# A change to a kernel

A Trainium2 kernel in Tile. Each change is traced through the code before it is run; then its result is given, and at the end why.

## The inputs

From the reference program:

~~~python
D_MODEL = 1024
BATCH = 1
SEQ = 256
DEPTH = 4
GRID_W = 64
CTX_LEN = 256
N_MIXERS = 3
N_ATTN_LAYERS = (DEPTH + 2) // N_MIXERS
N_POOL_LAYERS = (DEPTH + 1) // N_MIXERS
N_RET_LAYERS = DEPTH // N_MIXERS
ATTN_HEADS = 16
ATTN_KV_HEADS = 4
ATTN_GROUP = ATTN_HEADS // ATTN_KV_HEADS
HEAD_DIM = D_MODEL // ATTN_HEADS
WINDOW = 128
ATTN_BLOCK = 128
ROPE_BASE = 10000.0
NEG_INF = -1e30
POOL_WINDOWS = (2, 4, 8, 16)
POOL_GROUPS = len(POOL_WINDOWS)
POOL_GROUP_DIM = D_MODEL // POOL_GROUPS
RET_HEADS = 4
RET_DK = D_MODEL // RET_HEADS
RET_DV = 2 * RET_DK
RET_CHUNK = 128
RET_BWD_OFFSET = 0.5
FFN_HIDDEN = ((8 * D_MODEL + 3 * 256 - 1) // (3 * 256)) * 256
NORM_EPS = 1e-6
kernel_name = 'hybrid_interleaved_dit_block'
_drawn_inputs = setup_inputs
def setup_inputs(seed: int = 0) -> dict:
    key = jax.random.key(seed)
    ks = jax.random.split(key, 20)
    def nrm(k, shape, scale):
        return jax.random.normal(k, shape, jnp.float32) * scale
    qkv_cols = (ATTN_HEADS + 2 * ATTN_KV_HEADS) * HEAD_DIM
    ret_cols = 2 * RET_HEADS * RET_DK + 3 * RET_HEADS * RET_DV
    return {
        'x': nrm(ks[0], (BATCH, SEQ, D_MODEL), 1.0),
        'c': nrm(ks[1], (BATCH, D_MODEL), 1.0),
        'ctx': nrm(ks[2], (BATCH, CTX_LEN, D_MODEL), 1.0),
        'c_ctx': nrm(ks[3], (D_MODEL,), 1.0),
        'ada_w': nrm(ks[4], (DEPTH, D_MODEL, 6 * D_MODEL), 0.5 * D_MODEL ** -0.5),
        'ada_b': nrm(ks[5], (DEPTH, 6 * D_MODEL), 0.02),
        'norm_mix': 1.0 + nrm(ks[6], (DEPTH, D_MODEL), 0.1),
        'norm_ffn': 1.0 + nrm(ks[7], (DEPTH, D_MODEL), 0.1),
        'attn_w_qkv': nrm(ks[8], (N_ATTN_LAYERS, D_MODEL, qkv_cols), D_MODEL ** -0.5),
        'attn_w_o': nrm(ks[9], (N_ATTN_LAYERS, ATTN_HEADS * HEAD_DIM, D_MODEL), (ATTN_HEADS * HEAD_DIM) ** -0.5),
        'attn_q_norm': 1.0 + nrm(ks[10], (N_ATTN_LAYERS, HEAD_DIM), 0.1),
        'attn_k_norm': 1.0 + nrm(ks[11], (N_ATTN_LAYERS, HEAD_DIM), 0.1),
        'attn_sink': nrm(ks[12], (N_ATTN_LAYERS, ATTN_HEADS), 1.0),
        'pool_w': nrm(ks[13], (N_POOL_LAYERS, POOL_GROUPS, POOL_GROUP_DIM, POOL_GROUP_DIM), POOL_GROUP_DIM ** -0.5),
        'pool_scale': 1.0 + nrm(ks[14], (N_POOL_LAYERS, D_MODEL), 0.1),
        'ret_w_in': nrm(ks[15], (N_RET_LAYERS, D_MODEL, ret_cols), D_MODEL ** -0.5),
        'ret_w_o': nrm(ks[16], (N_RET_LAYERS, RET_HEADS * RET_DV, D_MODEL), (RET_HEADS * RET_DV) ** -0.5),
        'ffn_w_gate': nrm(ks[17], (DEPTH, D_MODEL, FFN_HIDDEN), D_MODEL ** -0.5),
        'ffn_w_up': nrm(ks[18], (DEPTH, D_MODEL, FFN_HIDDEN), D_MODEL ** -0.5),
        'ffn_w_down': nrm(ks[19], (DEPTH, FFN_HIDDEN, D_MODEL), FFN_HIDDEN ** -0.5),
    }
def setup_inputs(seed=0):
    import zlib
    import numpy as np
    out = dict(_drawn_inputs(seed))
    spreads = {}
    factors = {'attn_q_norm': 8.0, 'attn_k_norm': 8.0, 'attn_sink': 8.0}
    for name, (base, spread) in spreads.items():
        noise = np.random.default_rng([zlib.crc32(name.encode()), seed]).standard_normal(out[name].shape)
        drawn = base * np.exp(spread * noise) if base else spread * noise
        out[name] = jnp.asarray(drawn.astype(out[name].dtype))
    for name, factor in factors.items():
        out[name] = (out[name] * factor).astype(out[name].dtype)
    return out
~~~

## The kernel

This version passes the check below. Parts that the changes do not touch are left out, as marked.

~~~python
from collections import deque
from contextlib import ExitStack
import numpy as np
import concourse.bass as bass
import concourse.tile as tile
from concourse import mybir
from concourse.masks import make_identity
F32 = mybir.dt.float32
F32R = mybir.dt.float32r
BF16 = mybir.dt.bfloat16
I32 = mybir.dt.int32
AF = mybir.ActivationFunctionType
ALU = mybir.AluOpType
AX = mybir.AxisListType
P = 128
D = 1024
KT = 8
T = 256
NL = 4
HID = 2816
HC = 11
EPS = 1e-6
NT = 386
NS4 = 40
NTAIL = 2
LAT = slice(0, 256)
CTX = slice(256, 512)
STREAM = (LAT, CTX)
ADA_ORDER = (2, 0, 3, 1, 4, 5, 8, 6, 9, 7, 10, 11)
SM_ADAB, SM_NORM, SM_PSC, SM_GAIN, SM_SINK, SM_COS, SM_SIN, SM_C, SM_END = np.cumsum(
    [0, NL * 48, 2 * NL * 8, 8, 2 * 2 * 64, 2 * 16, 128, 128, 16]
).tolist()
def tb_cols(tb):
    return slice(tb * P, (tb + 1) * P)
class Builder:
    def __init__(self, ctx, tc, aps):
        self.tc, self.nc, self.a = tc, tc.nc, aps
        nc = self.nc
        pool = lambda name, **kw: ctx.enter_context(tc.tile_pool(name=name, **kw))
        self.cp = pool("const", bufs=1)
        self.s4p = pool("s4", bufs=1)
        self.scp = pool("sc", bufs=4)
        self.stp = pool("st", bufs=4)
        self.psp = pool("ps", bufs=8, space=bass.MemoryType.PSUM)
        self.s4free = deque(range(NS4))
        self.low = NS4
        self.owner = {}
        self.clock = 0.0
        self.later = []
        self.uid = 0
        self.keys = []
        self.tiles = {}
        self.rawt = {}
        self.ndma = self.nprep = self.ntake = 0
        self.la, self.ra = 3, 2
        self.pend = []
        self.adas = {}
        self.adepth = 4
        self.consts()
    def mark(self, label):
        pass
    def name(self, s):
        self.uid += 1
        return f"{s}_{self.uid}"
    def slot(self, dt=F32, shape=(P, 2, 512)):
        i = self.s4free.popleft()
        self.low = min(self.low, len(self.s4free))
        t = self.s4p.tile(list(shape), dt, tag=f"s4_{i}", name=self.name("s4"), bufs=1)
        self.owner[id(t)] = (i, t)
        return t
    def free(self, *ts):
        for t in ts:
            i, _ = self.owner.pop(id(t))
            self.s4free.append(i)
    def sc(self, dt=F32):
        return self.scp.tile([P, 512], dt, tag="sc", name=self.name("sc"), bufs=3)
    def sd(self, dt=F32):
        return self.scp.tile([P, 256], dt, tag="sd", name=self.name("sd"), bufs=6)
    def qr(self):
        return self.scp.tile([P, 256], F32, tag="qr", name=self.name("qr"), bufs=4)
    def st(self, n, tag, dt=F32, bufs=4):
        return self.stp.tile([P, n], dt, tag=tag, name=self.name(tag), bufs=bufs)
    def ps(self):
        return self.psp.tile([P, 512], F32, tag="ps", name=self.name("ps"), bufs=8)
    def mm(self, out, lhsT, rhs, start, stop):
        self.nc.tensor.matmul(out, lhsT, rhs, start=start, stop=stop, skip_group_check=True)
        n = rhs.free_size()
        self.clock += n * (0.000422 if lhsT.dtype == F32R else 0.0017)
    def tr(self, out, in_):
        self.nc.tensor.transpose(out, in_, self.ident)
        self.clock += 0.109
    def defer(self, dt, fn):
        self.later.append((self.clock + dt, fn))
    def poll(self):
        while self.later and self.later[0][0] <= self.clock:
            self.later.pop(0)[1]()
    def flush(self):
        while self.later:
            self.later.pop(0)[1]()
    def run(self, gen, n=None):
        i = 0
        while n is None or i < n:
            try:
                next(gen)
            except StopIteration:
                return False
            self.poll()
            i += 1
        return True
    def w_dma(self):
        t = self.slot(F32, (P, 1024))
        self.nc.sync.dma_start(t, self.a["wall"][self.ndma])
        self.rawt[self.ndma] = t
        self.ndma += 1
    def w_prep(self):
        i = self.nprep
        while self.ndma <= i:
            self.w_dma()
        raw = self.rawt.pop(i)
        h, lo = self.slot(F32R, (P, 1024)), self.slot(F32R, (P, 1024))
        self.nc.scalar.copy(h, raw)
        self.nc.vector.tensor_tensor(lo, raw, h.bitcast(F32), ALU.subtract)
        self.free(raw)
        self.tiles[i] = (h, lo)
        self.nprep += 1
    def w_pump(self):
        while self.nprep < min(NT, self.ntake + self.la) and len(self.s4free) > 3:
            self.w_prep()
        while self.ndma < min(NT, self.nprep + self.ra) and len(self.s4free) > 1:
            self.w_dma()
    def w_retire(self):
        for i in self.pend:
            self.free(*self.tiles.pop(i))
        self.pend = []
    def take(self, keys, hold=False):
        if not hold:
            self.w_retire()
        out = []
        for k in keys:
            b = len(self.keys)
            self.keys.append(k)
            i = b // 8
            self.ntake = i + 1
            while self.nprep <= i:
                self.w_prep()
            out.append((*self.tiles[i], b % 8))
            if b % 8 == 7:
                self.pend.append(i)
        self.w_pump()
        return out
    @staticmethod
    def blk(b, n=1):
        h, lo, p = b
        s = slice(p * P, (p + n) * P)
        return h[:, s], lo[:, s]
    def mmT(self, out, b, x, first, last):
        h, lo = self.blk(b)
        xh, xl = x
        self.mm(out, h, xh, first, False)
        self.mm(out, lo, xh, False, False)
        self.mm(out, h, xl, False, last)
    def mmR(self, out, x, w, first, last):
        xh, xl = x
        h, lo = w
        self.mm(out, xh, h, first, False)
        self.mm(out, xh, lo, False, False)
        self.mm(out, xl, h, False, last)
    def hx(self, k, cols):
        return self.h[k][:, 0, cols], self.h[k][:, 1, cols]
    def consts(self):
        nc, cp, a = self.nc, self.cp, self.a
        sm = self.small = cp.tile([P, SM_END], F32, name="small")
        nc.sync.dma_start(sm, a["small"])
        x = self.xall = cp.tile([P, KT, 512], F32, name="x")
        self.x = [x[:, k, :] for k in range(KT)]
        self.ident = cp.tile([P, P], F32, name="ident")
        make_identity(nc, self.ident)
        self.identb = cp.tile([P, P], BF16, name="identb")
        nc.vector.tensor_copy(self.identb, self.ident)
        self.maskb = cp.tile([P, 2, P], BF16, name="maskb")
        mraw = self.sd()
        nc.sync.dma_start(mraw, a["mask"])
        nc.vector.tensor_copy(self.maskb, mraw.rearrange("p (a b) -> p a b", a=2))
        self.ones = cp.tile([P, P], F32, name="ones")
        nc.gpsimd.memset(self.ones, 1.0)
        self.inv_d = cp.tile([P, 1], F32, name="inv_d")
        nc.gpsimd.memset(self.inv_d, 1.0 / D)
        self.cond = cp.tile([P, KT, 32], F32, name="cond")
        nc.gpsimd.memset(self.cond, 0.0)
        nc.scalar.activation(self.cond[:, :, 0:2], sm[:, SM_C:SM_END].rearrange("p (k c) -> p k c", c=2), AF.Silu)
        self.nsink = cp.tile([P, 32], F32, name="nsink")
        nc.vector.tensor_scalar(self.nsink, sm[:, SM_SINK:SM_COS], -1.0, None, ALU.mult)
        self.acc = [cp.tile([P, 256], F32, name=f"acc{s}") for s in range(2)]
        self.mods = {}
        self.nacc = [0, 0]
        self.dg, self.rps = {}, {}
    def newton(self, src, n, scale):
        V = self.nc.vector
        y = self.st(8, "ny")[:, :n]
        t = self.st(8, "nt")[:, :n]
        v = src
        if scale is not None:
            v = self.st(8, "nv")[:, :n]
            V.tensor_scalar(v, src, scale, EPS, ALU.mult, ALU.add)
        V.tensor_scalar(y.bitcast(I32), v.bitcast(I32), -0.5, float(0x5F3759DF), ALU.mult, ALU.add)
        for _ in range(3):
            V.scalar_tensor_tensor(t, y, -0.5, y, ALU.mult, ALU.mult)
            V.tensor_tensor(t, t, v, ALU.mult)
            V.scalar_tensor_tensor(y, t, 1.5, y, ALU.add, ALU.mult)
        return y
    def addsq(self, m, s):
        nc = self.nc
        first = self.nacc[s] == 0
        self.nacc[s] = (self.nacc[s] + 1) % KT
        xs = self.x[m][:, STREAM[s]]
        if first:
            nc.scalar.activation(self.acc[s], xs, AF.Square)
        else:
            q = self.sd()
            nc.scalar.activation(q, xs, AF.Square)
            if self.nacc[s] == 2:
                nc.vector.scalar_tensor_tensor(self.acc[s], self.acc[s], 8 * EPS, q, ALU.add, ALU.add)
            else:
                nc.vector.tensor_tensor(self.acc[s], self.acc[s], q, ALU.add)
    def norm1(self, s):
        nc = self.nc
        ps = self.ps()
        for b in range(2):
            self.mm(ps[:, b : b + 1], self.acc[s][:, tb_cols(b)], self.inv_d, True, True)
        self.clock += 0.8
        y = self.newton(ps[:, 0:2], 2, None)
        dg = self.sd()
        for b in range(2):
            nc.vector.tensor_scalar(dg[:, tb_cols(b)], self.ident, y[:, b : b + 1], None, ALU.mult)
        self.dg[s] = dg
    def norm2(self, s, A, B, ks=range(KT)):
        nc = self.nc
        if s == 0 and ks[0] == 0:
            self.h = [self.slot(F32R) for _ in range(KT)]
        if ks[0] == 0:
            ps = self.ps()
            for b in range(2):
                self.mm(ps[:, tb_cols(b)], self.ones, self.dg[s][:, tb_cols(b)], True, True)
            self.rps[s] = ps
        ps = self.rps[s]
        c = STREAM[s]
        for k in ks:
            hH, hL = self.h[k][:, 0, c], self.h[k][:, 1, c]
            xs, hf = self.sd(), self.sd()
            nc.vector.tensor_tensor(xs, self.x[k][:, c], ps[:, 0:256], ALU.mult)
            a_, b_ = A[:, k, s : s + 1], B[:, k, s : s + 1]
            nc.scalar.activation(hH, xs, AF.Identity, bias=b_, scale=a_)
            if k % 2 == 0:
                nc.vector.tensor_scalar(hf, xs, a_, b_, ALU.mult, ALU.add)
            else:
                nc.scalar.activation(hf, xs, AF.Identity, bias=b_, scale=a_)
            nc.vector.tensor_tensor(hL, hf, hH.bitcast(F32), ALU.subtract)
    def free_h(self):
        self.free(*self.h)
        self.h = None
    def boundary(self, ctail, A, B, lhead, chead, ctx=True, fill=()):
        if ctail is not None:
            self.run(ctail, 3)
        self.norm1(0)
        self.norm2(0, A, B)
        if ctail is not None:
            self.run(ctail)
        if ctx:
            self.norm1(1)
            self.norm2(1, A, B)
        self.mark(f"head.{self.uid}")
        self.run(lhead)
        if ctx:
            self.run(chead)
        for l, n in fill:
            self.run(self.ada_gen(l, n))
    def xupd(self, m, ps, s, gate, sq=False):
        c = STREAM[s]
        xs = self.x[m][:, c]
        self.nc.vector.scalar_tensor_tensor(xs, ps, gate[:, m, s : s + 1], xs, ALU.mult, ALU.add)
        if sq:
            self.addsq(m, s)
    def sec(self, l, i):
        return self.mods[l][:, i * 8 : (i + 1) * 8, :]
    def ada_state(self, l):
        if l not in self.adas:
            mod = self.cp.tile([P, 48, 2], F32, tag="mod", name=self.name("mod"), bufs=2)
            A = [self.cp.tile([P, KT, 2], F32, tag=f"A{w}", name=self.name("A"), bufs=2) for w in range(2)]
            self.mods[l] = mod
            self.mods[(l, "A", 0)], self.mods[(l, "A", 1)] = A
            self.adas[l] = {"flight": deque(), "issued": 0, "done": 0}
        return self.adas[l]
    def ada_issue(self, l, depth):
        a = self.ada_state(l)
        while a["issued"] < 48 and len(a["flight"]) < depth:
            ci, q = ADA_ORDER[a["issued"] // 4], a["issued"] % 4
            t = self.slot()
            self.nc.sync.dma_start(t, self.a["adaw"][l, ci, q].rearrange("p (k n) -> p k n", k=2))
            a["flight"].append(t)
            a["issued"] += 1
    def ada_gen(self, l, upto):
        nc, sm = self.nc, self.small
# ... lines 303 to 354 left out
    def ffn(self, l, ctail, ctx, bfill=(), fill=(), mid=None):
        nc = self.nc
        A, B, G = self.mods[(l, "A", 1)], self.sec(l, 3), self.sec(l, 5)
        cols = slice(0, 512) if ctx else LAT
# ... lines 359 to 361 left out
        def step():
            nonlocal nstep
            nstep += 1
            if nstep % 2 == 0:
                while fills and not self.run(fills[0], 1):
                    fills.pop(0)
        def wkeys(nm, j):
            return [(f"ffn_w_{nm}", l, ((k * P, P),), j * P) for k in range(KT)]
        def chunk(bg, bu, c, g):
            pg, pu = self.ps(), self.ps()
            n = c.stop - c.start
            for pt, bs in ((pg, bg), (pu, bu)):
                for k in range(KT):
                    self.mmT(pt[:, :n], bs[k], self.hx(k, c), k == 0, k == KT - 1)
                    yield
            sg = self.sc()
            nc.scalar.activation(sg[:, :n], pg[:, :n], AF.Silu)
            nc.vector.tensor_tensor(sg[:, :n], sg[:, :n], pu[:, :n], ALU.mult)
            nc.scalar.copy(g[:, 0, c], sg[:, :n])
            nc.vector.tensor_tensor(g[:, 1, c], sg[:, :n], g[:, 0, c].bitcast(F32), ALU.subtract)
        def down_part(bs, c, ps):
            n = c.stop - c.start
            for j in range(HC):
                self.mmT(ps[:, :n], bs[j], (gs[j][:, 0, c], gs[j][:, 1, c]), j == 0, j == HC - 1)
                yield
# ... lines 387 to 391 left out
                def head(c):
                    if not held:
                        self.w_retire()
                        for j in range(2):
                            held.append((self.take(wkeys("gate", j), True), self.take(wkeys("up", j), True)))
                    for j in range(2):
                        if len(gs) <= j:
                            gs.append(self.slot(F32R))
                        yield from chunk(*held[j], c, gs[j])
# ... lines 401 to 435 left out
        held = {m: self.take(dk(m), True) for m in range(KT - ntail, KT)}
        for f in fills:
            self.run(f)
        def tail(s):
            for m in range(KT - ntail, KT):
                ps = self.ps()
                yield from down_part(held[m], STREAM[s], ps)
                self.xupd(m, ps[:, 0:256], s, G, True)
            if s == 1:
                self.free(*gs)
# ... lines 446 to 474 left out
    def rope_tables(self, slot):
        nc, sm = self.nc, self.small
        V = nc.vector
# ... lines 478 to 480 left out
        for w in range(2):
            o = SM_GAIN + (slot * 2 + w) * 64
            g = self.cp.tile([P, 64], F32, tag=f"rg{w}", name=self.name("rg"), bufs=1)
            V.tensor_scalar(g, sm[:, o : o + 64], 0.125 if w == 0 else 1.0, None, ALU.mult)
            c = self.cp.tile([P, 2, 64], F32, tag=f"rc{w}", name=self.name("rc"), bufs=1)
            s = self.cp.tile([P, 2, 64], F32, tag=f"rs{w}", name=self.name("rs"), bufs=1)
# ... lines 487 to 495 left out
    def qk_prep(self, ps, tb, tabs, ss):
        nc = self.nc
        V = nc.vector
# ... lines 499 to 519 left out
    def attention(self, l, slot, ctail, need_ctx, bfill=(), fill=()):
        nc = self.nc
        V = nc.vector
        self.ada_state(l)
        A, B, G = self.mods[(l, "A", 0)], self.sec(l, 0), self.sec(l, 2)
        qtab, ktab = self.rope_tables(slot)
        KK, VT = [], []
# ... lines 527 to 532 left out
        held = []
        kr = {}
        ssk = self.st(16, "ssk", bufs=1)
        def kfin(s):
            rk = self.newton(ssk[:, s * 8 : s * 8 + 8], 8, 1.0 / 64)
            for i in range(2):
                o = kr[2 * s + i].rearrange("p (h d) -> p h d", d=64)
                V.tensor_tensor(o, o, rk[:, i * 4 : i * 4 + 4].unsqueeze(2).broadcast_to([P, 4, 64]), ALU.mult)
            self.defer(1.5, lambda: ktr(s))
# ... lines 542 to 557 left out
        def kv(tb):
            ps = self.ps()
            for k in range(KT):
                self.mmR(ps, self.hx(k, tb_cols(tb)), self.blk(held[4 * k], 4), k == 0, k == KT - 1)
                yield
            vv = VT[tb // 2][:, tb % 2, :].rearrange("p (g t d) -> p g t d", g=4, t=2)
            pv = ps[:, 256:512].rearrange("p (g d) -> p g d", g=4)
            nc.scalar.copy(vv[:, :, 0, :], pv)
            V.tensor_tensor(vv[:, :, 1, :], pv, vv[:, :, 0, :].bitcast(F32), ALU.subtract)
            kr[tb] = self.qk_prep(ps[:, 0:256], tb, ktab, ssk[:, tb * 4 : tb * 4 + 4])
            if tb % 2 == 1:
                kfin(tb // 2)
        def setup():
            if not held:
                self.w_retire()
                held.extend(self.take(kvkeys, True))
                KK.extend(self.slot(F32R) for _ in range(4))
                VT.extend(self.slot(F32R) for _ in range(2))
        def head(s):
            setup()
            for tb in (2 * s, 2 * s + 1):
                yield from kv(tb)
# ... lines 580 to 585 left out
        def step():
            while fgen and not self.run(fgen[0], 1):
                fgen.pop(0)
        tbs = range(4) if need_ctx else range(2)
        ssq = self.st(64, "ssq", bufs=1)
        rq = self.cp.tile([P, 4, 4, 4], F32, tag="rq", name=self.name("rq"), bufs=1)
        Q = {}
# ... lines 593 to 632 left out
        def fill(n):
            while n > 0 and fills:
                if self.run(fills[0], 1):
                    n -= 1
                else:
                    fills.popleft()
        Y = {}
# ... lines 640 to 726 left out
        def wo_blocks(gp, m):
            ks = []
            for hh in range(4):
                rows = tuple((((2 * gp + i) * 4 + hh) * 64, 64) for i in range(2))
                ks.append(("attn_w_o", slot, rows, m * P))
            return ks
        acols = slice(0, 512) if need_ctx else LAT
        def yx(gp, hh, c):
            h, lo = Y[gp, hh // 2]
            return h[:, hh % 2, c], lo[:, hh % 2, c]
        def wo_half0():
            for m in range(KT):
                bs = self.take(wo_blocks(0, m))
                ps = self.ps()
                n = acols.stop
                for hh in range(4):
                    self.mmT(ps[:, :n], bs[hh], yx(0, hh, acols), hh == 0, hh == 3)
                    yield
                for s in range(2 if need_ctx else 1):
                    self.xupd(m, ps[:, STREAM[s]], s, G)
            self.free(*Y[0, 0], *Y[0, 1])
# ... lines 748 to 786 left out
        def tail(s):
            c = STREAM[s]
            for m in range(KT):
                ps = self.ps()
                for hh in range(4):
                    self.mmT(ps[:, 0:256], heldo[m][hh], yx(1, hh, c), hh == 0, hh == 3)
                    yield
                self.xupd(m, ps[:, 0:256], s, G, True)
            if s == 1 or not need_ctx:
                self.free(*Y[1, 0], *Y[1, 1])
        self.run(tail(0))
        return tail(1) if need_ctx else None
    def pool_prep(self):
        nc = self.nc
        self.pm = []
        for i in range(2):
            raw = self.slot()
            nc.sync.dma_start(raw, self.a["pm"][i])
            h, lo = self.slot(F32R), self.slot(F32R)
            nc.scalar.copy(h, raw)
            nc.vector.tensor_tensor(lo, raw, h.bitcast(F32), ALU.subtract)
            self.free(raw)
            self.pm.append((h, lo))
    def pool(self, l, ctail, bfill):
        nc = self.nc
        A, B = self.mods[(l, "A", 0)], self.sec(l, 0)
        G = self.cp.tile([P, KT, 2], F32, name="pgate")
        nc.vector.tensor_tensor(
            G, self.sec(l, 2), self.small[:, SM_PSC : SM_PSC + 8].unsqueeze(2).broadcast_to([P, KT, 2]), ALU.mult
        )
        held = []
        U = {}
        def head(s):
            if not held:
                self.w_retire()
                held.extend(
                    self.take(
                        [("pool_w", g, ((kk * P, P),), c * P) for g in range(4) for kk in range(2) for c in range(2)], True
                    )
                )
            for tb in (2 * s, 2 * s + 1):
                U[tb] = (self.slot(F32R, (P, 1024)), self.slot(F32R, (P, 1024)))
                for half in range(2):
                    ps = self.ps()
                    for gg in range(2):
                        g = 2 * half + gg
                        for kk in range(2):
                            self.mmR(
                                ps[:, gg * 256 : (gg + 1) * 256], self.hx(2 * g + kk, tb_cols(tb)),
                                self.blk(held[4 * g + 2 * kk], 2), kk == 0, kk == 1,
                            )
                            yield
                    c = slice(half * 512, (half + 1) * 512)
                    uh, ul = U[tb]
                    nc.scalar.copy(uh[:, c], ps)
                    nc.vector.tensor_tensor(ul[:, c], ps, uh[:, c].bitcast(F32), ALU.subtract)
        self.mark(f"{l}.pool.bound")
        self.boundary(ctail, A, B, head(0), head(1), True, bfill)
        self.free_h()
        self.mark(f"{l}.pool.y")
        def tail(s):
            for m in range(KT):
                g, dt = m // 2, m % 2
                ps = self.ps()
                ph, pl = (z[:, g % 2, :] for z in self.pm[g // 2])
                for i in range(2):
                    u = U[2 * s + i]
                    c = slice(g * 256 + dt * P, g * 256 + (dt + 1) * P)
                    r = slice(i * 256, (i + 1) * 256)
                    self.mm(ps[:, 0:256], u[0][:, c], ph[:, r], i == 0, False)
                    self.mm(ps[:, 0:256], u[1][:, c], ph[:, r], False, False)
                    self.mm(ps[:, 0:256], u[0][:, c], pl[:, r], False, i == 1)
                    yield
                self.xupd(m, ps[:, 0:256], s, G, True)
            self.free(*U[2 * s], *U[2 * s + 1])
            if s == 1:
                self.free(*self.pm[0], *self.pm[1])
        self.run(tail(0))
        return tail(1)
    def retention(self, l, ctail, bfill=(), fill=()):
        nc = self.nc
        V = nc.vector
        A, B, G = self.mods[(l, "A", 0)], self.sec(l, 0), self.sec(l, 2)
        VV, SG, Z = {}, {}, {}
        def wide(col):
            return [("ret_w_in", 0, ((k * P, P),), col + c * P) for k in range(KT) for c in range(4)]
        def narrow(col):
            return [("ret_w_in", 0, ((k * P, P),), col) for k in range(KT)]
        def proj(held, tb, done):
            ps = self.ps()
            for k in range(KT):
                self.mmR(ps, self.hx(k, tb_cols(tb)), self.blk(held[4 * k], 4), k == 0, k == KT - 1)
                yield
            done(tb, ps)
        def vdone(hd):
            def f(tb, ps):
                t = VV[hd, tb] = self.slot(F32R)
                nc.scalar.copy(t[:, 0, :], ps)
                V.tensor_tensor(t[:, 1, :], ps, t[:, 0, :].bitcast(F32), ALU.subtract)
            return f
        def gdone(hd, w):
            def f(tb, ps):
                if tb % 2 == 0:
                    SG[hd, w, tb // 2] = self.slot()
                nc.scalar.activation(SG[hd, w, tb // 2][:, tb % 2, :], ps, AF.Silu)
            return f
        held0 = []
        def head(s):
            if not held0:
                self.w_retire()
                held0.extend(self.take(wide(2048), True))
            for tb in (2 * s, 2 * s + 1):
                yield from proj(held0, tb, vdone(0))
# ... lines 900 to 905 left out
        def step():
            while fgen and not self.run(fgen[0], 1):
                fgen.pop(0)
# ... lines 909 to 911 left out
        QK = {}
# ... lines 913 to 933 left out
        def strips(hd):
            t = self.slot()
            nc.sync.dma_start(t, self.a["strips"][hd])
            return t
        PM = {}
        FWD = {
# ... lines 940 to 943 left out
        BWD = {
# ... lines 945 to 948 left out
        def scores(hd, sts):
            qt, kt = QK[hd, 0], QK[hd, 1]
            pss = [self.ps() for _ in range(3)]
            def acc(out, kc, qc):
                for i in range(2):
                    kh, kl = kt[i][:, 0, kc], kt[i][:, 1, kc]
                    qh, ql = qt[i][:, 0, qc], qt[i][:, 1, qc]
                    self.mm(out, kh, qh, i == 0, False)
                    self.mm(out, kl, qh, False, False)
                    self.mm(out, kh, ql, False, i == 1)
# ... lines 959 to 981 left out
        def pblock(hd, w, jb, tb):
            tiles = PM[hd, w]
            if jb >= 2:
                t = tiles[jb - 2]
                c = tb_cols(tb)
            else:
                t = tiles[2]
                c = slice(jb * 256 + tb * P, jb * 256 + (tb + 1) * P)
            return t[:, 0, c], t[:, 1, c]
        KEYS = (
# ... lines 992 to 1027 left out
        def ztr(hd):
            Z[hd] = [self.slot(F32R) for _ in range(4)]
            for v in range(4):
                pt = self.ps()
                for tb in range(4):
                    self.tr(pt[:, tb_cols(tb)], SG[hd, 0, tb // 2][:, tb % 2, tb_cols(v)])
                z = Z[hd][v]
                nc.scalar.copy(z[:, 0, :], pt)
                V.tensor_tensor(z[:, 1, :], pt, z[:, 0, :].bitcast(F32), ALU.subtract)
                yield
            self.free(SG[hd, 0, 0], SG[hd, 0, 1])
        def wokeys(hd, m):
            return [("ret_w_o", 0, ((hd * 512 + v * P, P),), m * P) for v in range(4)]
        def wo(hd):
            for m in range(KT):
                bs = self.take(wokeys(hd, m))
                ps = self.ps()
                for v in range(4):
                    self.mmT(ps, bs[v], (Z[hd][v][:, 0, :], Z[hd][v][:, 1, :]), v == 0, v == 3)
                    yield
                for s in range(2):
                    self.xupd(m, ps[:, STREAM[s]], s, G)
            self.free(*Z[hd])
        for hd in range(4):
            sts = strips(hd)
# ... lines 1053 to 1062 left out
            for w in range(2):
                held = self.take(wide(4096 + w * 2048 + hd * 512))
                for tb in range(4):
                    self.run(proj(held, tb, gdone(hd, w)))
                    if w == 0 and tb == 0:
                        self.run(scores(hd, sts))
            if hd == 3:
# ... lines 1070 to 1072 left out
            self.mark(f"{l}.ret.after{hd}")
        self.free(rtab)
        while fgen:
            step()
        self.run(ztr(3))
        self.w_retire()
        held = [self.take(wokeys(3, m), True) for m in range(KT)]
        def tail(s):
            c = STREAM[s]
            for m in range(KT):
                ps = self.ps()
                for v in range(4):
                    self.mmT(ps[:, 0:256], held[m][v], (Z[3][v][:, 0, c], Z[3][v][:, 1, c]), v == 0, v == 3)
                    yield
                self.xupd(m, ps[:, 0:256], s, G, True)
            if s == 1:
                self.free(*Z[3])
        self.run(tail(0))
        return tail(1)
    def build(self):
        tail = self.attention(0, 0, None, True, (), ((0, 12),))
        tail = self.ffn(0, tail, True, ((1, 2),), ((1, 6),), self.pool_prep)
        tail = self.pool(1, tail, ((1, 10),))
        tail = self.ffn(1, tail, True, ((1, 12), (2, 1)), ((2, 4),))
        tail = self.retention(2, tail, ((2, 7),), ((2, 10),))
        tail = self.ffn(2, tail, True, ((2, 12), (3, 1)), ((3, 4),))
        tail = self.attention(3, 1, tail, False, ((3, 7),), ((3, 10),))
        self.ffn(3, tail, False, ((3, 12),))
        self.w_retire()
        assert len(self.keys) == NT * 8, len(self.keys) / 8
def build(tc, aps):
    with ExitStack() as ctx:
        b = Builder(ctx, tc, aps)
        b.build()
    return b.keys
def shape_constants():
    out = {}
    p = np.arange(128)
    t = np.arange(T, dtype=np.float32)
    nf = 16
    inv = (10000.0 ** (-np.arange(nf, dtype=np.float32) / nf)).astype(np.float32)
    row = np.floor(t / 64).astype(np.float32)
    col = (t % 64).astype(np.float32)
    ang = np.concatenate([row[:, None] * inv, col[:, None] * inv], -1).astype(np.float32)
    cos, sin = np.cos(ang), np.sin(ang)
    cos2 = np.concatenate([cos, cos], -1)
    sin2 = np.concatenate([-sin, sin], -1)
    lay = lambda z: z.reshape(2, 128, 64).transpose(1, 0, 2).reshape(128, 128)
    m = np.zeros((128, 2, 128), np.float32)
    q, j = p[:, None], p[None, :]
    m[:, 0, :][j > q] = -1e30
    m[:, 1, :][j < q] = -1e30
    rinv = (10000.0 ** (-np.linspace(0.0, 1.0, 128, dtype=np.float32))).astype(np.float32)
    rang = (rinv[:, None] * t[None, :]).astype(np.float32)
    out["cos"], out["sin"], out["mask"] = lay(cos2), lay(sin2), m.reshape(128, 256)
    out["rcos"], out["rsin"] = np.cos(rang), np.sin(rang)
    strips = np.zeros((8, 128, 512), np.float64)
    c = np.arange(512)[None, :]
    for h in range(4):
        lf = np.log1p(-(2.0 ** (-5.0 - h)))
        lb = np.log1p(-(2.0 ** (-5.5 - h)))
        df = c - p[:, None]
        db = p[:, None] + 384 - c
        strips[2 * h] = np.where(df >= 0, np.exp(np.maximum(df, 0) * lf), 0.0) / 16
        strips[2 * h + 1] = np.where(db >= 0, np.exp(np.maximum(db, 0) * lb), 0.0) / 16
    out["strips"] = strips.astype(np.float32)
    pm = np.zeros((4, T, T), np.float64)
    for g, w in enumerate((2, 4, 8, 16)):
        for i in range(T):
            lo, hi = max(i - w // 2, 0), min(i + w // 2, T)
            pm[g, lo:hi, i] = 1.0 / (hi - lo)
            pm[g, i, i] -= 1.0
    out["pm"] = pm.reshape(4, 2, 128, T).transpose(0, 2, 1, 3).reshape(4, 128, 512).astype(np.float32)
    return out
def host_layout(inp):
    con = shape_constants()
    f = lambda a: np.ascontiguousarray(a, dtype=np.float32)
    xT = np.concatenate([np.asarray(inp["x"])[0], np.asarray(inp["ctx"])[0]], 0).T
    xin = f(xT.reshape(KT, 128, 512).transpose(1, 0, 2))
    cc = np.stack([np.asarray(inp["c"])[0], np.asarray(inp["c_ctx"])], -1)
    part = lambda a: np.moveaxis(np.asarray(a).reshape(-1, 128), 1, 0)
    rep = lambda a: np.broadcast_to(np.asarray(a).reshape(1, -1), (128, np.asarray(a).size))
    gains = np.stack([np.asarray(inp["attn_q_norm"]), np.asarray(inp["attn_k_norm"])], 1)
    small = f(np.concatenate([
        part(inp["ada_b"]),
        part(inp["norm_mix"]),
# ... lines 1159 to 1162 left out
        con["cos"], con["sin"],
        cc.reshape(KT, 128, 2).transpose(1, 0, 2).reshape(128, 16),
    ], 1))
    ada = np.asarray(inp["ada_w"]).reshape(NL, 4, 2, 128, 12, 512).transpose(0, 4, 1, 3, 2, 5)
    return {
        "small": small,
        "xin": xin,
        "adaw": f(ada.reshape(NL, 12, 4, 128, 1024)),
        "pm": f(con["pm"].reshape(2, 2, 128, 512).transpose(0, 2, 1, 3)),
        "mask": f(con["mask"]),
        "rtab": f(np.concatenate([con["rcos"], con["rsin"]], 1)),
        "strips": f(con["strips"].reshape(4, 2, 128, 512).transpose(0, 2, 1, 3)),
# ... lines 1175 to 1188 left out
def kernel(**inputs):
# ... lines 1190 to 1195 left out
    aps = {n: nc.dram_tensor(n, s, F32, kind="ExternalInput").ap() for n, s in shapes.items()}
    aps["out"] = nc.dram_tensor("out_0_dram", (D, T), F32, kind="ExternalOutput").ap()
# ... lines 1198 to 1204 left out
~~~

## The check

Each version is built for the chip and then run in the instruction-level simulator with its race detector on. The run must end, and the outputs must be finite and agree with the reference within bounds. A version can fail by a data race, a semaphore race, a deadlock, NaN or inf, wrong values, a read of memory that it has not written, or a refusal by the build. The simulator fills memory that was never written with NaN and refuses most reads of bytes that still belong to an earlier tile. Tile gives a tile its slot at its first write; tiles of one tag take their slots in the order in which the code first writes them, while other ready work may be reordered; a deadlock over slots is found when the kernel is built.

## Change 1, to the kernel above

~~~diff
--- before.py
+++ after.py
@@ -1,3 +1,4 @@
+import heapq
 from collections import deque
 from contextlib import ExitStack
 import numpy as np
@@ -32,11 +33,316 @@
 ).tolist()
 def tb_cols(tb):
     return slice(tb * P, (tb + 1) * P)
+class Buf:
+    __slots__ = ("pool", "key", "shape", "dtype", "psum", "const", "real", "left", "bank", "seen")
+    def __init__(self, pool, key, shape, dtype, psum, const):
+        self.pool, self.key, self.shape, self.dtype = pool, key, shape, dtype
+        self.psum, self.const = psum, const
+        self.real = self.bank = None
+        self.left = 0
+        self.seen = False
+def _axes(side):
+    out, grp = [], None
+    for tok in side.replace("(", " ( ").replace(")", " ) ").split():
+        if tok == "(":
+            grp = []
+        elif tok == ")":
+            out.append(grp)
+            grp = None
+        elif grp is not None:
+            grp.append(tok)
+        else:
+            out.append([tok])
+    return out
+class View:
+    __slots__ = ("buf", "ops", "p0", "p1", "idx", "dtype", "_mask", "_real")
+    def __init__(self, buf, ops, p0, p1, idx, dtype):
+        self.buf, self.ops, self.p0, self.p1, self.idx, self.dtype = buf, ops, p0, p1, idx, dtype
+        self._mask = self._real = None
+    @property
+    def shape(self):
+        return (self.p1 - self.p0,) + self.idx.shape
+    def free_size(self):
+        return self.idx.size
+    def _new(self, op, idx, p0=None, p1=None, dtype=None):
+        return View(
+            self.buf, self.ops + (op,), self.p0 if p0 is None else p0, self.p1 if p1 is None else p1, idx,
+            dtype or self.dtype,
+        )
+    def __getitem__(self, key):
+        if not isinstance(key, tuple):
+            key = (key,)
+        a, b, _ = key[0].indices(self.p1 - self.p0)
+        return self._new(("get", key), self.idx[key[1:]], self.p0 + a, self.p0 + b)
+    def rearrange(self, pat, **sizes):
+        lhs, rhs = (_axes(x)[1:] for x in pat.split("->"))
+        dims, names = [], []
+        for grp, n in zip(lhs, self.idx.shape):
+            known = int(np.prod([sizes[g] for g in grp if g in sizes])) if len(grp) > 1 else 1
+            for g in grp:
+                d = n if len(grp) == 1 else sizes.get(g, n // known)
+                dims.append(d)
+                names.append(g)
+                sizes.setdefault(g, d)
+        idx = self.idx.reshape(dims)
+        order = [g for grp in rhs for g in grp]
+        idx = idx.transpose([names.index(g) for g in order])
+        idx = idx.reshape([int(np.prod([sizes[g] for g in grp])) for grp in rhs])
+        given = {k: v for k, v in sizes.items() if k in pat}
+        keep = {}
+        for grp in lhs:
+            if len(grp) > 1:
+                for g in grp[:-1]:
+                    keep[g] = given[g]
+        return self._new(("rearrange", pat, keep), idx)
+    def unsqueeze(self, ax):
+        return self._new(("unsqueeze", ax), np.expand_dims(self.idx, ax - 1))
+    def broadcast_to(self, shape):
+        return self._new(("broadcast_to", tuple(shape)), np.broadcast_to(self.idx, tuple(shape[1:])))
+    def bitcast(self, dt):
+        return self._new(("bitcast", dt), self.idx, dtype=dt)
+    def mask(self):
+        if self._mask is None:
+            if self.buf.psum:
+                self._mask = 1
+            else:
+                cols = 0
+                for g in np.unique(self.idx // 32).tolist():
+                    cols |= 1 << g
+                self._mask = 0
+                for q in range(self.p0 // 32, (self.p1 - 1) // 32 + 1):
+                    self._mask |= cols << (256 * q)
+        return self._mask
+    def real(self):
+        if self._real is None:
+            ap = self.buf.real
+            for op in self.ops:
+                if op[0] == "get":
+                    ap = ap[op[1]]
+                elif op[0] == "rearrange":
+                    ap = ap.rearrange(op[1], **op[2])
+                elif op[0] == "broadcast_to":
+                    ap = ap.broadcast_to(list(op[1]))
+                else:
+                    ap = getattr(ap, op[0])(op[1])
+            self._real = ap
+        return self._real
+class Op:
+    __slots__ = ("eng", "name", "args", "kw", "views", "succ", "npred", "ready", "cost", "prio", "bufs", "start", "lat", "opens")
+WAIT = 140
+class Recorder:
+    def __init__(self, tc):
+        self.tc = tc
+        self.ops = []
+        self.state = {}
+        self.count = {}
+        self.bias = 0
+        self.pools = {}
+        for e in ("tensor", "vector", "scalar", "gpsimd", "sync"):
+            setattr(self, e, _Eng(self, e))
+    def tile(self, pool, shape, dtype, tag, bufs=1, const=False):
+        psum = pool == "ps"
+        if psum:
+            key = None
+        else:
+            n = self.count.get((pool, tag), 0)
+            self.count[pool, tag] = n + 1
+            key = (pool, f"{tag}_{n % bufs}")
+        b = Buf(pool, key, list(shape), dtype, psum, const)
+        idx = np.arange(int(np.prod(shape[1:]))).reshape(shape[1:])
+        return View(b, (), 0, shape[0], idx, dtype)
+    def record(self, eng, name, args, kw):
+        op = Op()
+        op.eng, op.name, op.args, op.kw = eng, name, args, kw
+        op.succ, op.npred, op.ready, op.start = [], 0, 0, None
+        op.prio = len(self.ops) + self.bias
+        writes, reads = [], []
+        first = True
+        for a in args:
+            if isinstance(a, View):
+                (writes if first else reads).append(a)
+            first = False
+        for k, a in kw.items():
+            if isinstance(a, View):
+                (writes if k in ("accum_out", "out") else reads).append(a)
+        op.views = (writes, reads)
+        op.bufs = []
+        op.opens = None
+        preds = {}
+        for w, vs in ((False, reads), (True, writes)):
+            for v in vs:
+                b = v.buf
+                b.left += 1
+                op.bufs.append(b)
+                m = v.mask()
+                key = b.key if not b.psum else b
+                st = self.state.setdefault(key, [b, [], []])
+                if st[0] is not b:
+                    assert not b.seen, ("an old tile is used again", b.key, b.shape)
+                    for lst in st[1:]:
+                        for _, o in lst:
+                            preds[o] = 1
+                    st[0], st[1], st[2] = b, [], []
+                if not b.seen:
+                    b.seen = True
+                    assert w, ("a tile is read before it is written", b.key)
+                    if b.psum:
+                        op.opens = b
+                for mm, o in st[1]:
+                    if mm & m:
+                        preds[o] = 1
+                if w:
+                    for mm, o in st[2]:
+                        if mm & m:
+                            preds[o] = 1
+                    st[1] = [(x & ~m, o) for x, o in st[1] if x & ~m] + [(m, op)]
+                    st[2] = [(x & ~m, o) for x, o in st[2] if x & ~m]
+                elif not b.const:
+                    st[2].append((m, op))
+        preds.pop(op, None)
+        for o in preds:
+            o.succ.append(op)
+        op.npred = len(preds)
+        op.cost, op.lat = self.price(op)
+        self.ops.append(op)
+    def price(self, op):
+        w, r = op.views
+        e, name = op.eng, op.name
+        if e == "tensor":
+            if name == "transpose":
+                return 109, 180
+            n = r[1].free_size()
+            if r[0].dtype == F32R:
+                return max(109, n * 0.422), 180
+            if r[0].dtype == BF16:
+                return max(56, n * 0.422), 180
+            if r[0].shape[1] == 32:
+                return 229, 180
+            return max(107, n * 1.69), 180
+        if e == "sync":
+            return 60, 0
+        if e == "gpsimd":
+            return 300, WAIT
+        n = max(v.free_size() for v in w[:1] + r)
+        ptr = sum(1 for v in r if v.free_size() == 1) if n > 1 else 0
+        ps = any(v.buf.psum for v in w + r)
+        if e == "vector":
+            fast = not ps and name in ("tensor_scalar", "tensor_copy") and n > 16
+            return 69 + n * (0.52 if fast else 1.04) + 60 * ptr, WAIT
+        acc = 93 if "accum_out" in op.kw else 0
+        return (51 if ps else 93) + n * 0.833 + 93 * ptr + acc, WAIT
+    def schedule(self):
+        engs = ("tensor", "vector", "scalar", "sync", "gpsimd")
+        free = dict.fromkeys(engs, 0.0)
+        fut = {e: [] for e in engs}
+        avail = {e: [] for e in engs}
+        banks = [(0.0, i) for i in range(8)]
+        blocked = []
+        dma_free = 0.0
+        order = []
+        for op in self.ops:
+            if op.npred == 0:
+                heapq.heappush(fut[op.eng], (0.0, op.prio, id(op), op))
+        todo = len(self.ops)
+        while todo:
+            best = None
+            for e in engs:
+                if avail[e]:
+                    s = free[e]
+                elif fut[e]:
+                    s = max(free[e], fut[e][0][0])
+                else:
+                    continue
+                if best is None or s < best[0]:
+                    best = (s, e)
+            assert best is not None, "the schedule is stuck"
+            now, e = best
+            while fut[e] and fut[e][0][0] <= now:
+                _, p, i, op = heapq.heappop(fut[e])
+                heapq.heappush(avail[e], (p, i, op))
+            _, _, op = heapq.heappop(avail[e])
+            if op.opens is not None:
+                b = op.opens
+                if not banks:
+                    blocked.append(op)
+                    continue
+                if banks[0][0] > now:
+                    heapq.heappush(fut[e], (banks[0][0], op.prio, id(op), op))
+                    continue
+                b.bank = heapq.heappop(banks)[1]
+            op.start = now
+            todo -= 1
+            order.append(op)
+            end = now + op.cost
+            free[e] = end
+            done = end
+            if e == "sync":
+                size = op.views[0][0] if op.views[0] else op.views[1][0]
+                nb = size.free_size() * 4 * 128
+                t = max(now + 700, dma_free)
+                dma_free = t + nb / 358.0
+                done = dma_free + 1300
+            for b in op.bufs:
+                b.left -= 1
+                if b.psum and b.left == 0:
+                    heapq.heappush(banks, (done + 100, b.bank))
+                    for o in blocked:
+                        heapq.heappush(fut["tensor"], (done + 100, o.prio, id(o), o))
+                    blocked = []
+            for o in op.succ:
+                same = o.eng == e
+                if e == "tensor":
+                    r = end if same else end + op.lat
+                elif e == "sync":
+                    r = now + 1 if same else done
+                else:
+                    r = done + op.lat
+                if o.ready < r:
+                    o.ready = r
+                o.npred -= 1
+                if o.npred == 0:
+                    heapq.heappush(fut[o.eng], (o.ready, o.prio, id(o), o))
+        self.total = max(free.values())
+        return order
+    def emit(self, order):
+        nc = self.tc.nc
+        for op in order:
+            for v in op.views[0] + op.views[1]:
+                b = v.buf
+                if b.real is None:
+                    if b.psum:
+                        b.real = self.pools["ps"].tile(b.shape, b.dtype, tag=f"ps{b.bank}", name=self.fresh(), bufs=1)
+                    else:
+                        b.real = self.pools[b.pool].tile(b.shape, b.dtype, tag=b.key[1], name=self.fresh(), bufs=1)
+            real = lambda a: a.real() if isinstance(a, View) else a
+            args = [real(a) for a in op.args]
+            kw = {k: real(a) for k, a in op.kw.items()}
+            if op.name == "identity":
+                make_identity(nc, args[0])
+            else:
+                getattr(getattr(nc, op.eng), op.name)(*args, **kw)
+    def fresh(self):
+        self.count["names"] = self.count.get("names", 0) + 1
+        return f"t{self.count['names']}"
+class _Eng:
+    def __init__(self, rec, eng):
+        self.rec, self.eng = rec, eng
+    def __getattr__(self, name):
+        def call(*args, **kw):
+            self.rec.record(self.eng, name, args, kw)
+        return call
+class _Pool:
+    def __init__(self, rec, name):
+        self.rec, self.name = rec, name
+    def tile(self, shape, dtype, tag=None, name=None, bufs=1, const=False):
+        return self.rec.tile(self.name, shape, dtype, tag or name, bufs, const)
 class Builder:
     def __init__(self, ctx, tc, aps):
-        self.tc, self.nc, self.a = tc, tc.nc, aps
+        self.nc, self.a = Recorder(tc), aps
         nc = self.nc
-        pool = lambda name, **kw: ctx.enter_context(tc.tile_pool(name=name, **kw))
+        def pool(name, **kw):
+            nc.pools[name] = ctx.enter_context(tc.tile_pool(name=name, **kw))
+            return _Pool(nc, name)
         self.cp = pool("const", bufs=1)
         self.s4p = pool("s4", bufs=1)
         self.scp = pool("sc", bufs=4)
@@ -81,7 +387,7 @@
     def st(self, n, tag, dt=F32, bufs=4):
         return self.stp.tile([P, n], dt, tag=tag, name=self.name(tag), bufs=bufs)
     def ps(self):
-        return self.psp.tile([P, 512], F32, tag="ps", name=self.name("ps"), bufs=8)
+        return self.psp.tile([P, 512], F32, tag="ps")
     def mm(self, out, lhsT, rhs, start, stop):
         self.nc.tensor.matmul(out, lhsT, rhs, start=start, stop=stop, skip_group_check=True)
         n = rhs.free_size()
@@ -169,26 +475,26 @@
         return self.h[k][:, 0, cols], self.h[k][:, 1, cols]
     def consts(self):
         nc, cp, a = self.nc, self.cp, self.a
-        sm = self.small = cp.tile([P, SM_END], F32, name="small")
+        sm = self.small = cp.tile([P, SM_END], F32, name="small", const=True)
         nc.sync.dma_start(sm, a["small"])
         x = self.xall = cp.tile([P, KT, 512], F32, name="x")
         self.x = [x[:, k, :] for k in range(KT)]
-        self.ident = cp.tile([P, P], F32, name="ident")
-        make_identity(nc, self.ident)
-        self.identb = cp.tile([P, P], BF16, name="identb")
+        self.ident = cp.tile([P, P], F32, name="ident", const=True)
+        nc.gpsimd.identity(self.ident)
+        self.identb = cp.tile([P, P], BF16, name="identb", const=True)
         nc.vector.tensor_copy(self.identb, self.ident)
-        self.maskb = cp.tile([P, 2, P], BF16, name="maskb")
+        self.maskb = cp.tile([P, 2, P], BF16, name="maskb", const=True)
         mraw = self.sd()
         nc.sync.dma_start(mraw, a["mask"])
         nc.vector.tensor_copy(self.maskb, mraw.rearrange("p (a b) -> p a b", a=2))
-        self.ones = cp.tile([P, P], F32, name="ones")
+        self.ones = cp.tile([P, P], F32, name="ones", const=True)
         nc.gpsimd.memset(self.ones, 1.0)
-        self.inv_d = cp.tile([P, 1], F32, name="inv_d")
+        self.inv_d = cp.tile([P, 1], F32, name="inv_d", const=True)
         nc.gpsimd.memset(self.inv_d, 1.0 / D)
         self.cond = cp.tile([P, KT, 32], F32, name="cond")
         nc.gpsimd.memset(self.cond, 0.0)
         nc.scalar.activation(self.cond[:, :, 0:2], sm[:, SM_C:SM_END].rearrange("p (k c) -> p k c", c=2), AF.Silu)
-        self.nsink = cp.tile([P, 32], F32, name="nsink")
+        self.nsink = cp.tile([P, 32], F32, name="nsink", const=True)
         nc.vector.tensor_scalar(self.nsink, sm[:, SM_SINK:SM_COS], -1.0, None, ALU.mult)
         self.acc = [cp.tile([P, 256], F32, name=f"acc{s}") for s in range(2)]
         self.mods = {}
@@ -229,7 +535,7 @@
             self.mm(ps[:, b : b + 1], self.acc[s][:, tb_cols(b)], self.inv_d, True, True)
         self.clock += 0.8
         y = self.newton(ps[:, 0:2], 2, None)
-        dg = self.sd()
+        dg = self.acc[s]
         for b in range(2):
             nc.vector.tensor_scalar(dg[:, tb_cols(b)], self.ident, y[:, b : b + 1], None, ALU.mult)
         self.dg[s] = dg
@@ -1104,6 +1410,9 @@
     with ExitStack() as ctx:
         b = Builder(ctx, tc, aps)
         b.build()
+        order = b.nc.schedule()
+        with tc.manual_schedule():
+            b.nc.emit(order)
     return b.keys
 def shape_constants():
     out = {}
~~~

### Trace

1. The diff, in order.
   - `heapq` is imported.
   - `Buf`, `_axes` and `View` are added. They are symbolic tiles and access patterns, carrying an index array, a 32-element-granular mask and a lazily built real access pattern.
   - `Op` and `Recorder` are added: `tile` (key `tag_{n % bufs}`), `record` (dependences), `price`, `schedule` (eight PSUM banks) and `emit` (tags `ps{bank}` and keys, all `bufs=1`). `_Eng` and `_Pool` forward to them.
   - `Builder.__init__` makes `self.nc` a `Recorder` and wraps the pools.
   - `ps()` drops its name and `bufs=8`.
   - `consts` marks `small`, `ident`, `identb`, `maskb`, `ones`, `inv_d` and `nsink` as `const`, and identity becomes a recorded op.
   - `norm1` writes the diagonal into `self.acc[s]` instead of an `sd` tile.
   - `build` schedules, then emits under `tc.manual_schedule()`.

2. Does `View` rebuild the same access patterns? Take `sm[:, SM_C:SM_END].rearrange("p (k c) -> p k c", c=2)`. The index length is 16, `known` is 2, so k = 16 // 2 = 8 and c = 2. `keep` holds every name of a group but the last, so the real call is given k=8, which implies c=2. For `"p (g t d) -> p g t d"` with g=4, t=2 on 512 elements, known is 8, d is 64, and `keep` is g and t. `unsqueeze(2)` on shape (P, 4) expands index axis 1, giving (4, 1), and broadcasting to (4, 64) is legal. `self.x[k][:, c]` replays two gets, as the former code did on the tile. The printed patterns agree.

3. Are reads and writes classified correctly? The first positional view is the write; `out` and `accum_out` are writes, and everything else, including `bias=` and `scale=`, is a read. A store with a DRAM pattern first sets `first = False` before the SBUF view, so that view is a read. The printed calls all put the output first. Lines of `qk_prep`, `scores`, `unit`, `start` and others are left out and are not guessed at.

4. Can the dependence state lose an edge? A read takes edges from overlapping writers; a write takes edges from overlapping writers and readers, then strips the covered bits from both lists. A stripped entry already precedes the new writer, so the order stays transitive. An op reading and writing the same `xs` in `xupd` meets itself in `st[2]`; `preds.pop(op, None)` removes that. `x` has 4096 elements, hence 128 groups, below the 256-bit stride per quadrant. Coarse groups only add edges. Nothing is lost.

5. `const` tiles skip reader tracking. Would a later write then overtake a reader? `ident`, `identb`, `maskb`, `ones`, `inv_d`, `small` and `nsink` are each written once in `consts` and never reallocated. `cond` is written twice and is deliberately not const. Reads still take an edge from the writer.

6. Slot rotation. The fourth `sc` tile has n = 3 and key `sc_0`. Its first write sees `st[0] is not b`, takes edges from all remaining accesses of the first tile, and resets the state. A late use of the old tile would trip `assert not b.seen`. In `norm2` each trip takes two `sd` tiles; trip 0 uses 0 and 1, trip 3 returns to 0 and 1, and trip 7 ends there after finishing each pair inside its trip. `newton` uses `ny`, `nt`, `nv` with four slots and the printed callers consume `y` at once. For `s4_{i}`, `free` follows the last recorded use in the printed bodies. `mod` has two keys: layer 2 takes `mod_0` during layer 1's feed-forward, after layer 0 is done.

7. The diagonal in `acc[s]`. Recorded order: two matmuls read `acc[s]` against `inv_d` into `ps`; `newton` reads `ps`; `tensor_scalar` writes `acc[s][:, tb_cols(b)]`; `norm2` reads it against `ones`; a later `addsq` overwrites with `Square` when `nacc[s] == 0`. The write is after the matmul reads, by value and by edge. Could stream 1's sums be destroyed early? `boundary` runs `norm1(0)` and `norm2(0)` on `acc[0]` only, then drains `ctail`, whose `addsq` calls touch `acc[1]`, and only then `norm1(1)`. Eight squares wrap `nacc` to 0, so the next round overwrites and never adds to the diagonal. Both tiles are [P, 256] fp32, so shape and type match.

8. PSUM accumulation under reordering. A PSUM mask is always 1 and the state key is the `Buf` itself, so all writes to one bank tile stay in recorded order, and readers and later writers are ordered. In `norm1`, the groups in columns 0 and 1 both use start; the Trainium skill's PSUM page says a start clears bits over the whole bank, not data. The first group is one complete matmul, so its data survives. In `pool`, the `gg=0` group finishes before `gg=1` starts, and the WAW chain keeps that.

9. PSUM slots. `left` is counted per view while recording and decremented per view when scheduled, so a bank returns only after its last access is in `order`. An opener scheduled later is emitted later. With tag `ps{bank}` and `bufs=1`, eight tags of one 2 KiB bank make the eight banks the former pool had. Each new tile on a tag follows all accesses of the old one, so no old tile is read after its slot passes on. Two engines reading one bank get no recorder edge, but Tile still serializes same-bank pairs of two engines.

10. Can the emitted order hang? `order` receives an op only after every predecessor was appended, and bank and slot reuse obey the same sequence. It is therefore one valid serial order, and every in-order queue follows a subsequence of it; a wait always points backwards. DMA completion is not inferred from queue order: the model's `now + 1` for sync successors only affects the modelled `ready` time, while Tile makes the real waits.

11. Could `schedule` itself stop at "the schedule is stuck"? Eight open PSUM tiles would all have to await work that depends on a blocked opener, for example weights whose slots it keeps from being freed. Blocked ops are returned to `fut["tensor"]` on each bank release, and lower `prio` wins. Weights are taken in recorded order, which limits this, but the printed lines cannot replay the whole schedule. This remains a possibility only.

12. Space: the keyed tags have the same counts and sizes as before (`sd` six, `sc` three, forty `s4`), so the footprint does not grow. No new engine operand appears; identity still goes through `make_identity` with a whole tile.

13. Weighing. No certain fault was found. The riskiest new access is the diagonal written over `acc[s]`, closed by the recorded WAR edge and by `addsq` restarting with an overwrite. Residual risk is an assertion in recording or scheduling, or a method used in unseen lines that `View` lacks. The forecast is a pass.

Verdict before the run: it passes the check (chance of passing: 84 in 100).

### Result

The version deadlocked.

~~~text
DeadlockException: Deadlock detected!
Tile t3110_17117 (needed by I-17118, InstDMACopy from kernel.py::323) is waiting for a slot of tag 's4_2_0' of pool 's4' (bufs=1); all of that tag's slots are held by t3006_16479.
Tile t3102_17078 (needed by I-17079, InstTensorScalarPtr from kernel.py::323) is waiting for a slot of tag 'sd_0' of pool 'sc' (bufs=1); all of that tag's slots are held by t3092_17028.
If the tiles on a line above must be live at the same time, raise bufs= for their tag or give some of them another tag.
  line 1507, in kernel: with tile.TileContext(nc) as tc:
~~~

## Trying a fix

I-17079 waits for `sd_0`, held by `t3092_17028`; the DMA I-17118 waits for `s4_2_0`, held by `t3006_16479`. In `record`, a new tile's first write takes edges from its predecessor's accesses; then `st[0], st[1], st[2] = b, [], []` forgets them. A second write on disjoint columns overlaps nothing and gets no edge. `schedule` may put it before the old tile's last accesses; emitted so, it waits for a slot that work queued behind it must release. Likely such a partial write began the cycle, and the DMA, a whole-tile load in the printed code, is stuck behind it. Steps 4 and 6 missed this. Every access must follow the opener, which already follows the old tile; keeping that one op in `st` covers all keyed tiles.

~~~diff
--- before.py
+++ after.py
@@ -177,11 +177,12 @@
                 m = v.mask()
                 key = b.key if not b.psum else b
-                st = self.state.setdefault(key, [b, [], []])
+                st = self.state.setdefault(key, [b, [], [], op])
                 if st[0] is not b:
                     assert not b.seen, ("an old tile is used again", b.key, b.shape)
-                    for lst in st[1:]:
+                    for lst in st[1:3]:
                         for _, o in lst:
                             preds[o] = 1
-                    st[0], st[1], st[2] = b, [], []
+                    st[0], st[1], st[2], st[3] = b, [], [], op
+                preds[st[3]] = 1
                 if not b.seen:
                     b.seen = True
~~~

Every access of a keyed tile now follows its first recorded write, which follows all accesses of the slot's former tile, so no emitted request for a slot precedes a use of its holder. An op's edge to itself is removed by `preds.pop(op, None)`. Edges still point backwards in recorded order, and no space is added. The extra edges could leave all eight PSUM banks open and trip "the schedule is stuck"; left-out lines may hide another fault. A pass is likelier. Chance of passing: 77 in 100.

The patched version passed the check.

The run confirms that following the opener removes the deadlock; the patched version was not run on a chip. The patch cures the fault and keeps the change, but gives up some freedom: a later part of a tile can no longer be scheduled before its first write. No other place to mend shows. That such a partial write began the cycle, with the DMA "stuck behind it", was a guess: the message does not settle which wait began the cycle.

## Why change 1 failed

The rule comes from the code: every SBUF tile is emitted with `bufs=1` in an order that `manual_schedule` fixes, so the `Recorder` itself must order every write of a new tile after the old tile's accesses. Before the change the builder's calls reached Tile in code order: a slot of `s4` was freed in the code before its next tile was written, so both halves of a tile such as `SG` came after the old tile's uses.

On a chip. The build stops while the instructions are being ordered, so no program exists and nothing reaches a chip.

The trace in hindsight. Step 6 met the fault and passed it: "Its first write sees `st[0] is not b`, takes edges from all remaining accesses of the first tile, and resets the state." It assumed that one write stands for the whole tile. A second trip by hand over `SG`, or over `uh[:, c]` with half 0 and half 1, would have shown a second write whose mask meets no entry of the old tile.

Step 4's "Nothing is lost" holds within one tile and not across the change of tile. Step 10's "bank and slot reuse obey the same sequence" is true of PSUM banks, where the opener takes the bank and the mask is 1, but false of SBUF slots before the patch. Its "a wait always points backwards" falls with it, since a wait for a slot could point at an access later in the order. Step 11 looked for a stop in `schedule`, whose assertion is not what fired; the patched version passed without meeting it.

Step 6 also miscounted: from `sd` slot 0, trip 7 of `norm2` takes tiles 14 and 15, which are slots 2 and 3, not 0 and 1.

To carry over. Where a hand-written recorder reorders ops over reused slots, follow the second, disjoint partial write of a new tile and check that it too is ordered after the old tile's accesses.
